# Slot tags of the index-path rotary tiles in the attention scratch pool of a fused DSA/MoBA hybrid layer

A Trainium2 kernel in Tile, reviewed for correctness before it was run.

## The reference

~~~python
import jax, jax.numpy as jnp
from jax import lax
import numpy as np
D_MODEL = 1024
BATCH = 1
SEQ = 256
DEPTH = 1
HEAD_DIM = 64
N_HEADS_DSA = (D_MODEL // 2) // HEAD_DIM
N_HEADS_MOBA = (D_MODEL // 2) // HEAD_DIM
W_DSA = N_HEADS_DSA * HEAD_DIM
W_MOBA = N_HEADS_MOBA * HEAD_DIM
N_IDX_HEADS = 4
IDX_DIM = 64
DSA_TOPK = 256
MOBA_BLOCK = 256
MOBA_TOPK = 3
D_FF = ((8 * D_MODEL // 3 + 255) // 256) * 256
D_PLE = 256
ROPE_THETA = 10000.0
EPS = 1e-6
DSA_Q_BLOCK = 128
MOBA_Q_BLOCK = 16
IN_SPLITS = (W_DSA, HEAD_DIM, HEAD_DIM, N_IDX_HEADS * IDX_DIM, IDX_DIM, N_IDX_HEADS,
             W_MOBA, W_MOBA, W_MOBA)
N_IN = sum(IN_SPLITS)
kernel_name = "hymba_dsa_moba_hybrid_layer"
def rmsnorm(x, g):
    xf = x.astype(jnp.float32)
    y = xf * lax.rsqrt(jnp.mean(xf * xf, axis=-1, keepdims=True) + EPS)
    return (y * g.astype(jnp.float32)).astype(x.dtype)
def layernorm(x, g):
    xf = x.astype(jnp.float32)
    mu = jnp.mean(xf, axis=-1, keepdims=True)
    var = jnp.mean(jnp.square(xf - mu), axis=-1, keepdims=True)
    return ((xf - mu) * lax.rsqrt(var + EPS) * g.astype(jnp.float32)).astype(x.dtype)
def rope(x, pos):
    half = x.shape[-1] // 2
    inv = ROPE_THETA ** (-jnp.arange(half, dtype=jnp.float32) / half)
    ang = pos.astype(jnp.float32)[:, None] * inv[None, :]
    cos = jnp.cos(ang)[:, None, :]
    sin = jnp.sin(ang)[:, None, :]
    x1 = x[..., :half].astype(jnp.float32)
    x2 = x[..., half:].astype(jnp.float32)
    return jnp.concatenate([x1 * cos - x2 * sin, x2 * cos + x1 * sin], axis=-1).astype(x.dtype)
def dsa_attention(q, k, v, q_idx, k_idx, w_idx):
    B, L, H, D = q.shape
    top = min(DSA_TOPK, L // 4)
    n_blocks = L // DSA_Q_BLOCK
    key_pos = jnp.arange(L)
    b_ix = jnp.arange(B)[:, None, None]
    w_s = w_idx.astype(jnp.float32) * (N_IDX_HEADS ** -0.5) * (IDX_DIM ** -0.5)
    scale = D ** -0.5
    def one_block(c):
        t0 = c * DSA_Q_BLOCK
        qb = lax.dynamic_slice_in_dim(q, t0, DSA_Q_BLOCK, axis=1)
        qib = lax.dynamic_slice_in_dim(q_idx, t0, DSA_Q_BLOCK, axis=1)
        wb = lax.dynamic_slice_in_dim(w_s, t0, DSA_Q_BLOCK, axis=1)
        qpos = t0 + jnp.arange(DSA_Q_BLOCK)
        causal = key_pos[None, :] <= qpos[:, None]
        rel = jax.nn.relu(jnp.einsum('bthd,bsd->bths', qib, k_idx).astype(jnp.float32))
        score = jnp.einsum('bth,bths->bts', wb, rel)
        score = jnp.where(causal[None], score, -jnp.inf)
        _, idx = lax.top_k(score, top)
        ks = k[b_ix, idx]
        vs = v[b_ix, idx]
        valid = idx <= qpos[None, :, None]
        logits = jnp.einsum('bthd,btkd->bthk', qb, ks).astype(jnp.float32) * scale
        logits = jnp.where(valid[:, :, None, :], logits, -jnp.inf)
        prob = jax.nn.softmax(logits, axis=-1).astype(v.dtype)
        return jnp.einsum('bthk,btkd->bthd', prob, vs)
    out = lax.map(one_block, jnp.arange(n_blocks))
    return out.transpose(1, 0, 2, 3, 4).reshape(B, L, H, D)
def moba_attention(q, k, v):
    B, L, H, D = q.shape
    nb = -(-L // MOBA_BLOCK)
    pad = nb * MOBA_BLOCK - L
    kp = jnp.pad(k, ((0, 0), (0, pad), (0, 0), (0, 0)))
    vp = jnp.pad(v, ((0, 0), (0, pad), (0, 0), (0, 0)))
    k_blk = kp.reshape(B, nb, MOBA_BLOCK, H, D).transpose(0, 3, 1, 2, 4)
    v_blk = vp.reshape(B, nb, MOBA_BLOCK, H, D).transpose(0, 3, 1, 2, 4)
    k_mean = jnp.mean(k_blk.astype(jnp.float32), axis=3)
    n_sel = min(MOBA_TOPK, nb - 1)
    b_ix = jnp.arange(B)[:, None, None, None]
    h_ix = jnp.arange(H)[None, None, :, None]
    blk_ids = jnp.arange(nb)
    own_off = jnp.arange(MOBA_BLOCK)
    scale = D ** -0.5
    n_chunks = L // MOBA_Q_BLOCK
    def one_chunk(c):
        t0 = c * MOBA_Q_BLOCK
        j = t0 // MOBA_BLOCK
        qb = lax.dynamic_slice_in_dim(q, t0, MOBA_Q_BLOCK, axis=1)
        qpos = t0 + jnp.arange(MOBA_Q_BLOCK)
        k_own = lax.dynamic_slice_in_dim(kp, j * MOBA_BLOCK, MOBA_BLOCK, axis=1)
        v_own = lax.dynamic_slice_in_dim(vp, j * MOBA_BLOCK, MOBA_BLOCK, axis=1)
        own_mask = (j * MOBA_BLOCK + own_off)[None, :] <= qpos[:, None]
        l_own = jnp.einsum('bthd,bshd->bths', qb, k_own).astype(jnp.float32) * scale
        l_own = jnp.where(own_mask[None, :, None, :], l_own, -jnp.inf)
        if n_sel == 0:
            prob = jax.nn.softmax(l_own, axis=-1).astype(v.dtype)
            return jnp.einsum('bths,bshd->bthd', prob, v_own)
        gate = jnp.einsum('bthd,bhnd->bthn', qb.astype(jnp.float32), k_mean)
        gate = jnp.where(blk_ids < j, gate, -jnp.inf)
        _, sel = lax.top_k(gate, n_sel)
        valid = sel < j
        k_sel = k_blk[b_ix, h_ix, sel]
        v_sel = v_blk[b_ix, h_ix, sel]
        l_past = jnp.einsum('bthd,bthnsd->bthns', qb, k_sel).astype(jnp.float32) * scale
        l_past = jnp.where(valid[..., None], l_past, -jnp.inf)
        l_past = l_past.reshape(B, MOBA_Q_BLOCK, H, n_sel * MOBA_BLOCK)
        prob = jax.nn.softmax(jnp.concatenate([l_past, l_own], axis=-1), axis=-1).astype(v.dtype)
        p_past = prob[..., :n_sel * MOBA_BLOCK]
        p_own = prob[..., n_sel * MOBA_BLOCK:]
        v_sel = v_sel.reshape(B, MOBA_Q_BLOCK, H, n_sel * MOBA_BLOCK, D)
        return (jnp.einsum('bthk,bthkd->bthd', p_past, v_sel)
                + jnp.einsum('bths,bshd->bthd', p_own, v_own))
    out = lax.map(one_chunk, jnp.arange(n_chunks))
    return out.transpose(1, 0, 2, 3, 4).reshape(B, L, H, D)
def setup_inputs(seed: int = 0) -> dict:
    key = jax.random.key(seed)
    ks = jax.random.split(key, 16)
    f32 = jnp.float32
    nrm = lambda k, shape, fan_in: jax.random.normal(k, shape, f32) * (fan_in ** -0.5)
    gain = lambda k, n: 1.0 + 0.02 * jax.random.normal(k, (DEPTH, n), f32)
    return {
        "x": jax.random.normal(ks[0], (BATCH, SEQ, D_MODEL), f32),
        "p": jax.random.normal(ks[1], (DEPTH, BATCH, SEQ, D_PLE), f32),
        "g_attn": gain(ks[2], D_MODEL),
        "w_in": nrm(ks[3], (DEPTH, D_MODEL, N_IN), D_MODEL),
        "g_idx_k": gain(ks[4], IDX_DIM),
        "w_out": nrm(ks[5], (DEPTH, W_DSA + W_MOBA, D_MODEL), W_DSA + W_MOBA),
        "g_ffn": gain(ks[6], D_MODEL),
        "w_gate": nrm(ks[7], (DEPTH, D_MODEL, D_FF), D_MODEL),
        "w_up": nrm(ks[8], (DEPTH, D_MODEL, D_FF), D_MODEL),
        "w_down": nrm(ks[9], (DEPTH, D_FF, D_MODEL), D_FF),
        "g_ple": gain(ks[10], D_MODEL),
        "w_ple_gate": nrm(ks[11], (DEPTH, D_MODEL, D_MODEL), D_MODEL),
        "w_ple_proj": nrm(ks[12], (DEPTH, D_PLE, D_MODEL), D_PLE),
        "g_final": 1.0 + 0.02 * jax.random.normal(ks[13], (D_MODEL,), f32),
    }
def reference(x, p, g_attn, w_in, g_idx_k, w_out, g_ffn, w_gate, w_up, w_down,
              g_ple, w_ple_gate, w_ple_proj, g_final):
    B, L, _ = x.shape
    pos = jnp.arange(L)
    offs = [int(o) for o in np.cumsum(IN_SPLITS)[:-1]]
    h = x
    for i in range(DEPTH):
        a = rmsnorm(h, g_attn[i])
        proj = a @ w_in[i]
        qa, ka, va, qi, ki, wi, qb, kb, vb = jnp.split(proj, offs, axis=-1)
        qa = rope(qa.reshape(B, L, N_HEADS_DSA, HEAD_DIM), pos)
        ka = rope(ka.reshape(B, L, 1, HEAD_DIM), pos)[:, :, 0]
        qi = rope(qi.reshape(B, L, N_IDX_HEADS, IDX_DIM), pos)
        ki = rope(layernorm(ki, g_idx_k[i]).reshape(B, L, 1, IDX_DIM), pos)[:, :, 0]
        qb = rope(qb.reshape(B, L, N_HEADS_MOBA, HEAD_DIM), pos)
        kb = rope(kb.reshape(B, L, N_HEADS_MOBA, HEAD_DIM), pos)
        vb = vb.reshape(B, L, N_HEADS_MOBA, HEAD_DIM)
        y_a = dsa_attention(qa, ka, va, qi, ki, wi).reshape(B, L, W_DSA)
        y_b = moba_attention(qb, kb, vb).reshape(B, L, W_MOBA)
        h = h + jnp.concatenate([y_a, y_b], axis=-1) @ w_out[i]
        f = rmsnorm(h, g_ffn[i])
        h = h + (jax.nn.silu(f @ w_gate[i]) * (f @ w_up[i])) @ w_down[i]
        u = rmsnorm(h, g_ple[i])
        h = h + jax.nn.sigmoid(u @ w_ple_gate[i]) * (p[i] @ w_ple_proj[i])
    return rmsnorm(h, g_final)
_drawn_inputs = setup_inputs
def setup_inputs(seed=0):
    import zlib
    import numpy as np
    out = dict(_drawn_inputs(seed))
    spreads = {}
    factors = {'g_attn': 2.886, 'g_idx_k': 4.099, 'g_ffn': 4.084, 'g_ple': 8.0, 'g_final': 2.734}
    for name, (base, spread) in spreads.items():
        noise = np.random.default_rng([zlib.crc32(name.encode()), seed]).standard_normal(out[name].shape)
        drawn = base * np.exp(spread * noise) if base else spread * noise
        out[name] = __import__('jax').numpy.asarray(drawn.astype(out[name].dtype))
    for name, factor in factors.items():
        out[name] = (out[name] * factor).astype(out[name].dtype)
    return out
~~~

## The kernel before

This version deadlocked:

~~~text
DeadlockException: Deadlock detected!
Tile qb0_434 (needed by I-436, InstTensorTensor from kernel.py::263) is waiting for a slot of tag 'r0' of pool 'a2' (bufs=2); all of that tag's slots are held by r0_0_355, r0_1_370.
Tile g3_0_518 (needed by I-528, InstMatmult from kernel.py::252) is waiting for a slot of tag 'acc' of pool 'ps_acc' (bufs=4); all of that tag's slots are held by g1_0_255, g1_1_256, g2_0_446, g2_1_447.
Tile hi10_522 (needed by I-523, InstTensorCopy from kernel.py::101) is waiting for a slot of tag 'hi' of pool 'wp' (bufs=3); all of that tag's slots are held by hi7_419, hi8_450, hi9_479.
Tile raw13_750 (needed by I-751, InstDMACopy from kernel.py::92) is waiting for a slot of tag 'raw' of pool 'wp' (bufs=3); all of that tag's slots are held by raw10_520, raw11_576, raw12_648.
Tile gBfin_1259 (needed by I-1260, InstDMACopy from kernel.py::522) is waiting for a slot of tag 'gB' of pool 'act' (bufs=2); all of that tag's slots are held by gBffn_1255, gBple_1257.
If the tiles on a line above must be live at the same time, raise bufs= for their tag or give some of them another tag.
  line 737, in kernel: with _tile.TileContext(nc) as tc:
~~~

~~~python
from contextlib import ExitStack
import concourse.bass as bass
import concourse.tile as tile
from concourse import mybir
from concourse.masks import make_identity
from concourse._compat import with_exitstack
F32 = mybir.dt.float32
F32R = mybir.dt.float32r
BF16 = mybir.dt.bfloat16
I32 = mybir.dt.int32
AF = mybir.ActivationFunctionType
ALU = mybir.AluOpType
AX = mybir.AxisListType
P = 128
D = 1024
KD = D // P
NT = 2
DFF = 2816
KF = DFF // P
NQ = 512
EPS = 1e-6
BIG = 1e30
NEG = -3.0e38
SENT = -3.3e38
TOPK = 64
LOOK = 3
WARM = 36
NS = 2
W0 = 452
AW = 1 + 256 + W0
URG = 100
IN_GROUPS = [(512, 964), (964, 1476), (1476, 1988), (1988, 2500), (0, 512)]
FF_BLOCKS = [(b * NQ, min(NQ, DFF - b * NQ)) for b in range((DFF + NQ - 1) // NQ)]
def _chunks():
    out = []
    order = [(1, k, 1) for k in range(NS)] + [(1, k, 2) for k in range(NS, KD, 2)]
    order += [(g, k, 4) for g in range(2, 5) for k in (0, 4)]
    out += [(f"g{g}", k, nk, IN_GROUPS[g][1] - IN_GROUPS[g][0], "w_in", IN_GROUPS[g][0]) for g, k, nk in order]
    out.append(("pp", 0, 2, D, "w_ple_proj", 0))
    out += [("wo", k0, 2, D, "w_out", 0) for k0 in (4, 6, 0, 2)]
    for b, (f0, fw) in enumerate(FF_BLOCKS):
        out += [(f"f{b}_{j}", k0, 4, fw, w, f0) for j, w in enumerate(("w_gate", "w_up")) for k0 in (0, 4)]
    out += [("wd", k0, 2, D, "w_down", 0) for k0 in range(0, KF, 2)]
    out += [(f"pg{c}", k0, 4, NQ, "w_ple_gate", c * NQ) for c in range(2) for k0 in (0, 4)]
    return out
CHUNKS = _chunks()
@with_exitstack
def layer_kernel(
    ctx: ExitStack,
    tc: tile.TileContext,
    xa: bass.AP,
    x: bass.AP,
    pT: bass.AP,
    w: bass.AP,
    g_k: bass.AP,
    g_ffn: bass.AP,
    g_ple: bass.AP,
    g_fin: bass.AP,
    cs: bass.AP,
    out: bass.AP,
):
    nc = tc.nc
    ctx.enter_context(tc.manual_schedule(engines={mybir.EngineType.PE}))
    cst = ctx.enter_context(tc.tile_pool(name="cst", bufs=1))
    wp = ctx.enter_context(tc.tile_pool(name="wp", bufs=3))
    act = ctx.enter_context(tc.tile_pool(name="act", bufs=1))
    sm = ctx.enter_context(tc.tile_pool(name="sm", bufs=2))
    ps_acc = ctx.enter_context(tc.tile_pool(name="ps_acc", bufs=4, space=bass.MemoryType.PSUM))
    ps_aux = ctx.enter_context(tc.tile_pool(name="ps_aux", bufs=4, space=bass.MemoryType.PSUM))
    def acc(name):
        return ps_acc.tile([P, NQ], F32, tag="acc", name=name)
    def aux(name):
        return ps_aux.tile([P, NQ], F32, tag="aux", name=name)
    chunks, off = [], 0
    for kind, k0, nk, width, _, _ in CHUNKS:
        n = P * nk * width
        chunks.append((kind, k0, w[off : off + n].rearrange("(p n) -> p n", p=P), nk, width))
        off += n
    index = {(c[0], c[1]): i for i, c in enumerate(chunks)}
    ready = {}
    state = {"hi": 0, "lo": 0}
    tiles = {}
    def load(upto):
        while state["hi"] <= min(upto, len(chunks) - 1):
            i = state["hi"]
            kind, k0, src, nk, cw = chunks[i]
            n = nk * cw
            if nk == 1:
                raw = a2.tile([P, n], F32, tag="pr", name=f"raw{i}", bufs=4)
            else:
                raw = wp.tile([P, 2048], F32, tag="raw", name=f"raw{i}")
            nc.sync.dma_start(raw[:, :n], src)
            if i == len(chunks) - 1:
                hi = state["ff"].tile([P, 2048], F32R, tag="hidH", name=f"hi{i}", bufs=1)
            elif nk == 1:
                hi = a2.tile([P, n], F32R, tag="rt2", name=f"hi{i}")
            else:
                hi = wp.tile([P, 2048], F32R, tag="hi", name=f"hi{i}")
            step = cw * max(1, min(nk, 1024 // cw))
            for o in range(0, n, step):
                nc.scalar.copy(hi[:, o : o + step], raw[:, o : o + step])
            tiles[i] = (raw, hi)
            state["hi"] += 1
    def split(upto):
        load(upto)
        while state["lo"] <= min(upto, len(chunks) - 1):
            i = state["lo"]
            kind, k0, src, nk, cw = chunks[i]
            n = nk * cw
            raw, hi = tiles.pop(i)
            if i == len(chunks) - 1:
                lo = state["ff"].tile([P, 2048], F32R, tag="hidL", name=f"lo{i}", bufs=1)
            elif nk == 1:
                lo = a2.tile([P, n], F32R, tag="r0", name=f"lo{i}")
            else:
                lo = wp.tile([P, 2048], F32R, tag="lo", name=f"lo{i}")
            step = cw * max(1, min(nk, 1024 // cw))
            for o in range(0, n, step):
                e = o + step
                nc.vector.tensor_tensor(
                    lo[:, o:e], raw[:, o:e], hi[:, o:e].bitcast(F32), op=ALU.subtract
                )
            ready[i] = (
                hi[:, :n].rearrange("p (k w) -> p k w", k=nk),
                lo[:, :n].rearrange("p (k w) -> p k w", k=nk),
            )
            state["lo"] += 1
    def need(kind, k0):
        i = index[(kind, k0)]
        load(i + LOOK)
        split(i)
        return ready[i]
    def mm3(ps, aH, aL, wH, wL, start, stop):
        nc.tensor.matmul(ps, aH, wH, start=start, stop=False)
        nc.tensor.matmul(ps, aH, wL, start=False, stop=False)
        nc.tensor.matmul(ps, aL, wH, start=False, stop=stop)
    def urgent():
        return tc.high_priority(offset=URG)
    def tsl(t):
        return slice(t * P, (t + 1) * P)
    def rsqrt(m, n, name):
        y = sm.tile([P, n], F32, tag=f"rs_y{n}", name=f"{name}_y", bufs=6)
        i = sm.tile([P, n], I32, tag=f"rs_i{n}", name=f"{name}_i")
        a = sm.tile([P, n], F32, tag=f"rs_a{n}", name=f"{name}_a")
        h = sm.tile([P, n], F32, tag=f"rs_h{n}", name=f"{name}_h")
        nc.vector.tensor_scalar(i, m.bitcast(I32), 1, None, op0=ALU.arith_shift_right)
        nc.vector.tensor_scalar(y.bitcast(I32), i, -1.0, float(0x5F3759DF), op0=ALU.mult, op1=ALU.add)
        nc.vector.tensor_scalar(h, m, -0.5, None, op0=ALU.mult)
        for _ in range(3):
            if n == 1:
                nc.vector.scalar_tensor_tensor(a, y, h, y, op0=ALU.mult, op1=ALU.mult)
            else:
                nc.vector.tensor_tensor(a, y, y, op=ALU.mult)
                nc.vector.tensor_tensor(a, a, h, op=ALU.mult)
            nc.vector.scalar_tensor_tensor(y, a, 1.5, y, op0=ALU.add, op1=ALU.mult)
        return y
    actx = ExitStack()
    at = actx.enter_context(tc.tile_pool(name="at", bufs=1))
    a2 = actx.enter_context(tc.tile_pool(name="a2", bufs=2))
    wz = wp.tile([P, P], BF16, tag="pTr", name="wz", bufs=1)
    nc.vector.memset(wz, 0.0)
    wps = aux("warm")
    for i in range(WARM):
        nc.tensor.matmul(wps[:, :P], wz, wz, start=i == 0, stop=i == WARM - 1)
    XH = act.tile([P, KD, 256], F32R, tag="XH", name="XH")
    XL = act.tile([P, KD, 256], F32R, tag="XL", name="XL")
    g0 = {}
    pair = {}
    def load_a(k):
        if k < NS:
            raw = a2.tile([P, AW], F32, tag="pT", name=f"a{k}", bufs=2)
            hi = a2.tile([P, W0], F32R, tag="lg", name=f"ahi{k}")
            lo = a2.tile([P, W0], F32R, tag="rel", name=f"alo{k}")
        else:
            if k % 2 == 0:
                pair["raw"] = wp.tile([P, 2048], F32, tag="raw", name=f"a{k}")
                pair["hi"] = wp.tile([P, 2048], F32R, tag="hi", name=f"ahi{k}")
                pair["lo"] = wp.tile([P, 2048], F32R, tag="lo", name=f"alo{k}")
            j = k % 2
            raw = pair["raw"][:, j * AW : (j + 1) * AW]
            hi = pair["hi"][:, j * W0 : (j + 1) * W0]
            lo = pair["lo"][:, j * W0 : (j + 1) * W0]
        nc.sync.dma_start(raw, xa[k * P * AW : (k + 1) * P * AW].rearrange("(p n) -> p n", p=P))
        gain, xk, wk = raw[:, 0:1], raw[:, 1:257], raw[:, 257:AW]
        nc.scalar.activation(XH[:, k, :], xk, AF.Copy, scale=gain)
        if k == 0:
            nc.vector.tensor_copy(hi, wk)
        else:
            nc.scalar.copy(hi, wk)
        nc.vector.scalar_tensor_tensor(
            XL[:, k, :], xk, gain, XH[:, k, :].bitcast(F32), op0=ALU.mult, op1=ALU.subtract
        )
        nc.vector.tensor_tensor(lo, wk, hi.bitcast(F32), op=ALU.subtract)
        g0[k] = (hi, lo)
    for k in range(KD):
        load_a(k)
        if k < NS:
            split(k)
    split(NS + 2)
    h = act.tile([P, NT, D], F32, tag="h", name="h")
    nc.sync.dma_start(h, x)
    cst_cs = cst.tile([P, NT, P], F32, tag="cs", name="cst_cs")
    nc.sync.dma_start(cst_cs, cs)
    gk = cst.tile([P, 64], F32, tag="gk", name="gk")
    nc.sync.dma_start(gk, g_k.partition_broadcast(P))
    mm = sm.tile([P, 2 * NT], F32, tag="mm", name="mm")
    m_x = mm[:, 0:NT]
    ssx = sm.tile([P, NT], F32, tag="ssx", name="ssx")
    for t in range(NT):
        junk = wp.tile([P, D], BF16, tag="pTr", name=f"junk{t}", bufs=1)
        nc.scalar.activation(junk, h[:, t, :], AF.Square, accum_out=ssx[:, t : t + 1])
    load(NS + 3)
    ident = cst.tile([P, P], F32, tag="ident", name="ident")
    make_identity(nc, ident)
    ones = cst.tile([P, 1], F32, tag="ones", name="ones")
    nc.gpsimd.memset(ones, 1.0)
    with actx:
        cadd = at.tile([P, 256], F32, tag="cadd", name="cadd")
        init = at.tile([P, 256], F32, tag="init", name="init")
        for tl, fill in ((cadd, BIG), (init, NEG)):
            nc.gpsimd.memset(tl, 0.0)
            nc.gpsimd.affine_select(
                out=tl[:, P:256], in_=tl[:, P:256], pattern=[[-1, P]], compare_op=ALU.is_ge,
                fill=fill, base=0, channel_multiplier=1,
            )
        kcs = at.tile([P, NT, P], F32, tag="kcs", name="kcs")
        qcs = at.tile([P, NT, P], F32, tag="qcs", name="qcs")
        yH = act.tile([P, KD, 256], F32R, tag="yH", name="yH")
        yL = act.tile([P, KD, 256], F32R, tag="yL", name="yL")
        idxT = at.tile([P, 4, 256], F32, tag="idxT", name="idxT")
        qbT = at.tile([P, 4, 256], F32, tag="qbT", name="qbT")
        kbT = at.tile([P, 4, 256], F32, tag="kbT", name="kbT")
        qaT = at.tile([P, 4, 256], F32, tag="qaT", name="qaT")
        va = at.tile([P, NT, 64], F32, tag="va", name="va")
        vb = at.tile([P, NT, NQ], F32, tag="vb", name="vb")
        w4 = at.tile([P, NT, 4], F32, tag="w4", name="w4")
        dmask = at.tile([P, NT, 256], F32, tag="dmask", name="dmask")
        plan = {}
        def tick(*key):
            for f in plan.pop(key, ()):
                f()
        def piece(g, pss, k, ts):
            if g == 0:
                (wH, wL), r = g0[k], slice(None)
            else:
                c0 = max(c[1] for c in chunks if c[0] == f"g{g}" and c[1] <= k)
                wH, wL = need(f"g{g}", c0)
                wH, wL = wH[:, k - c0, :], wL[:, k - c0, :]
            width = wH.shape[1]
            for n, (aT, wT) in enumerate(((XH, wH), (XL, wH), (XH, wL)) if len(ts) > 1 else ((XH, wH), (XH, wL), (XL, wH))):
                for t in ts:
                    nc.tensor.matmul(
                        pss[t][:, :width], aT[:, k, tsl(t)], wT,
                        start=k == 0 and n == 0, stop=k == KD - 1 and n == 2,
                    )
        def group(g, pss, first=0):
            for i in range(first, KD):
                for k in (i - i % 2, i - i % 2 + 1):
                    piece(g, pss, k, (i % 2,))
                tick(f"g{g}", i)
        def rope(dst, src, tab, nh, name):
            t2 = a2.tile([P, 8, 64], F32, tag="rt2", name=f"{name}_t2")
            nc.vector.tensor_tensor(dst, src, tab[:, 0:64].unsqueeze(1).to_broadcast([P, nh, 64]), op=ALU.mult)
            nc.vector.tensor_tensor(
                t2[:, :nh, 0:32], src[:, :, 32:64], tab[:, 64:96].unsqueeze(1).to_broadcast([P, nh, 32]), op=ALU.mult
            )
            nc.vector.tensor_tensor(
                t2[:, :nh, 32:64], src[:, :, 0:32], tab[:, 96:128].unsqueeze(1).to_broadcast([P, nh, 32]), op=ALU.mult
            )
            nc.vector.tensor_tensor(dst, dst, t2[:, :nh, :], op=ALU.add)
        r0s = {}
        rxk = {}
        def evac_g0(pss):
            mv = sm.tile([P, NT, 2], F32, tag="mv", name="mv", bufs=1)
            for t in range(NT):
                st = sm.tile([P, 6], F32, tag="st", name=f"st{t}")
                nc.vector.bn_stats(st, pss[t][:, 384:448])
                nc.vector.bn_aggr(mv[:, t, :], st)
            nc.vector.tensor_scalar(m_x, ssx, 1.0 / D, EPS, op0=ALU.mult, op1=ALU.add)
            nc.vector.scalar_tensor_tensor(mm[:, NT : 2 * NT], m_x, EPS, mv[:, :, 1], op0=ALU.mult, op1=ALU.add)
            rr = rsqrt(mm, 2 * NT, "rx")
            rx, sk = rr[:, 0:NT], rr[:, NT : 2 * NT]
            rq = sm.tile([P, NT], F32, tag="rq", name="rq", bufs=1)
            nc.vector.tensor_scalar(rq, rx, -0.125, None, op0=ALU.mult)
            rxk["rx"] = rx
            for t in range(NT):
                nc.scalar.activation(kcs[:, t, :], cst_cs[:, t, :], AF.Copy, scale=rx[:, t : t + 1])
            for t in range(NT):
                nc.scalar.activation(qcs[:, t, :], cst_cs[:, t, :], AF.Copy, scale=rq[:, t : t + 1])
                nc.scalar.activation(va[:, t, :], pss[t][:, 64:128], AF.Copy, scale=rx[:, t : t + 1])
                nc.vector.tensor_scalar(
                    w4[:, t, :], pss[t][:, 448:452], rx[:, t : t + 1], 0.0625, op0=ALU.mult, op1=ALU.mult
                )
            for t in range(NT):
                r0 = a2.tile([P, 8, 64], F32, tag="r0", name=f"r0_{t}")
                kn = sm.tile([P, 64], F32, tag="kn", name=f"kn{t}")
                nc.vector.tensor_scalar(
                    kn, pss[t][:, 384:448], mv[:, t, 0:1], sk[:, t : t + 1], op0=ALU.subtract, op1=ALU.mult
                )
                nc.vector.tensor_tensor(kn, kn, gk, op=ALU.mult)
                rope(r0[:, 6:8, :], kn.unsqueeze(1).to_broadcast([P, 2, 64]), cst_cs[:, t, :], 2, f"ki{t}")
                rope(r0[:, 0:6, :], pss[t][:, 0:384].rearrange("p (h d) -> p h d", d=64), kcs[:, t, :], 6, f"r0{t}")
                nc.vector.tensor_copy(r0[:, 1, :], r0[:, 0, :])
                r0s[t] = r0
        def transpose4(src, dstT, t, name):
            pt = aux(name)
            for b in range(4):
                nc.tensor.transpose(pt[:, b * P : (b + 1) * P], src[:, b * P : (b + 1) * P], ident)
            with urgent():
                nc.scalar.copy(dstT[:, :, tsl(t)], pt.rearrange("p (b n) -> p b n", b=4))
        def tp_idx(t):
            transpose4(r0s[t].rearrange("p h d -> p (h d)"), idxT, t, f"tidx{t}")
        ropes = {}
        def evac_rope(g, pss, tabs, name):
            for t in range(NT):
                r = a2.tile([P, 8, 64], F32, tag="r0", name=f"{name}{t}")
                rope(r, pss[t].rearrange("p (h d) -> p h d", d=64), tabs[:, t, :], 8, f"{name}{t}")
                ropes[(g, t)] = r
        def tp_rope(g, t, dstT):
            transpose4(ropes[(g, t)].rearrange("p h d -> p (h d)"), dstT, t, f"tr{g}{t}")
        scores = {}
        def qk_idx(t):
            n = (t + 1) * P
            s = scores[t] = a2.tile([P, 256], F32, tag="score", name=f"score{t}")
            off = 256 - n
            rels = []
            for e in range(2):
                ps = aux(f"qki{t}_{e}")
                r = slice(64 * e, 64 * e + 64)
                for i in range(2):
                    nc.tensor.matmul(
                        ps[:, i * n : (i + 1) * n], idxT[r, 1 + i, tsl(t)], idxT[r, 3, 0:n], start=True, stop=True
                    )
                rel = a2.tile([P, NQ], F32, tag="rel", name=f"rel{t}_{e}")
                nc.scalar.activation(rel[:, : 2 * n], ps[:, : 2 * n], AF.Relu)
                rels.append(rel)
            for hd in range(4):
                i = hd // 2
                prev = init[:, off:256] if hd == 0 else s[:, :n]
                nc.vector.scalar_tensor_tensor(
                    s[:, :n], rels[hd % 2][:, i * n : (i + 1) * n], w4[:, t, hd : hd + 1], prev, op0=ALU.mult, op1=ALU.add
                )
        def topk(t):
            n = (t + 1) * P
            off = 256 - n
            s = scores[t]
            m8 = sm.tile([P, 8], F32, tag="m8", name=f"m8_{t}")
            for _ in range(TOPK // 8):
                nc.vector.max(m8, s[:, :n])
                nc.vector.match_replace(s[:, :n], m8, s[:, :n], SENT)
            nc.vector.tensor_scalar(dmask[:, t, :n], s[:, :n], -3.2e38, BIG, op0=ALU.is_gt, op1=ALU.mult)
            nc.vector.tensor_tensor(dmask[:, t, :n], dmask[:, t, :n], cadd[:, off:256], op=ALU.max)
        class Unit:
            def __init__(self, kind, t, h0):
                self.kind, self.t, self.h0 = kind, t, h0
                self.n = (t + 1) * P
                self.nb = NQ // self.n
                self.name = f"{kind}{t}{h0}"
            def qk(self):
                t, n, nb = self.t, self.n, self.nb
                nh = 2 * nb
                pss = [aux(f"qk_{self.name}{e}") for e in range(2)]
                for i in range(nb):
                    for e in range(2):
                        r = slice(64 * e, 64 * e + 64)
                        pair = self.h0 // 2 + i
                        if self.kind == "a":
                            q, k = qaT[r, pair, tsl(t)], idxT[r, 0, 0:n]
                        else:
                            q, k = qbT[r, pair, tsl(t)], kbT[r, pair, 0:n]
                        nc.tensor.matmul(pss[e][:, i * n : (i + 1) * n], q, k, start=True, stop=True)
                mask = dmask[:, t, :n] if self.kind == "a" else cadd[:, 256 - n : 256]
                self.pr = []
                mn = sm.tile([P, 8], F32, tag="mn", name=f"mn_{self.name}", bufs=3)
                su = sm.tile([P, 8], F32, tag="su", name=f"su_{self.name}", bufs=3)
                rc = sm.tile([P, 8], F32, tag="rc", name=f"rc_{self.name}", bufs=3)
                for e in range(2):
                    ps = pss[e]
                    lg = a2.tile([P, NQ], F32, tag="lg", name=f"lg_{self.name}{e}")
                    pr = a2.tile([P, NQ], F32, tag="pr", name=f"pr_{self.name}{e}", bufs=4)
                    for i in range(nb):
                        sl = slice(i * n, (i + 1) * n)
                        j = e * nb + i
                        nc.vector.tensor_tensor_reduce(
                            lg[:, sl], ps[:, sl], mask, 1.0, 3.0e38, ALU.add, ALU.min, mn[:, j : j + 1]
                        )
                    for i in range(nb):
                        sl = slice(i * n, (i + 1) * n)
                        j = e * nb + i
                        nc.scalar.activation(
                            pr[:, sl], lg[:, sl], AF.Exp, bias=mn[:, j : j + 1], scale=-1.0, accum_out=su[:, j : j + 1]
                        )
                    je = slice(e * nb, (e + 1) * nb)
                    nc.vector.reciprocal(rc[:, je], su[:, je])
                    p3 = pr.rearrange("p (i n) -> p i n", i=nb)
                    nc.vector.tensor_tensor(p3, p3, rc[:, je].unsqueeze(2).to_broadcast([P, nb, n]), op=ALU.mult)
                    self.pr.append(pr)
                self.pT = a2.tile([P, 2, NQ], F32, tag="pT", name=f"pT_{self.name}", bufs=2)
            def tp(self, e):
                pt = aux(f"pt_{self.name}{e}")
                for b in range(4):
                    nc.tensor.transpose(pt[:, b * P : (b + 1) * P], self.pr[e][:, b * P : (b + 1) * P], ident)
                with urgent():
                    nc.scalar.copy(self.pT[:, e, :], pt)
            def pv(self):
                t, nb = self.t, self.nb
                ns = t + 1
                pv = aux(f"pv_{self.name}")
                for i in range(nb):
                    for s in range(ns):
                        for e in range(2):
                            hd = self.h0 + 2 * i + e
                            v = va[:, s, :] if self.kind == "a" else vb[:, s, hd * 64 : (hd + 1) * 64]
                            b = i * ns + s
                            nc.tensor.matmul(
                                pv[64 * e : 64 * e + 64, i * P : (i + 1) * P],
                                v, self.pT[:, e, b * P : (b + 1) * P], start=s == 0, stop=s == ns - 1,
                            )
                k0 = (0 if self.kind == "a" else 4) + self.h0 // 2
                src = pv[:, : nb * P].rearrange("p (k n) -> p k n", k=nb)
                with urgent():
                    nc.scalar.copy(yH[:, k0 : k0 + nb, tsl(t)], src)
                    nc.vector.tensor_tensor(
                        yL[:, k0 : k0 + nb, tsl(t)], src, yH[:, k0 : k0 + nb, tsl(t)].bitcast(F32), op=ALU.subtract
                    )
        B = [Unit("b", t, h0) for t, h0 in ((0, 0), (1, 0), (1, 4))]
        A = [Unit("a", t, h0) for t, h0 in ((0, 0), (1, 0), (1, 4))]
        def at_tick(key, *fs):
            plan.setdefault(key, []).extend(fs)
        def tp(u, e):
            return lambda: u.tp(e)
        at_tick(("g3", 0), lambda: tp_idx(0))
        at_tick(("g3", 1), lambda: tp_idx(1))
        at_tick(("g3", 2), lambda: tp_rope(1, 0, qbT))
        at_tick(("g3", 3), lambda: tp_rope(1, 1, qbT))
        at_tick(("g3", 4), lambda: qk_idx(0))
        at_tick(("g3", 5), lambda: qk_idx(1))
        at_tick(("g3", 7), lambda: tp_rope(2, 0, kbT))
        at_tick(("g4", 0), lambda: tp_rope(2, 1, kbT))
        at_tick(("g4", 1), B[0].qk)
        at_tick(("g4", 3), B[1].qk)
        at_tick(("g4", 5), tp(B[0], 0))
        at_tick(("g4", 6), tp(B[0], 1))
        at_tick(("g4", 6), B[2].qk)
        at_tick(("g4", 7), lambda: topk(0), B[0].pv)
        at_tick(("pp", 0), tp(B[1], 0))
        at_tick(("pp", 0), lambda: topk(1))
        at_tick(("pp", 1), tp(B[1], 1))
        at_tick(("pp", 2), B[1].pv, tp(B[2], 0))
        at_tick(("pp", 3), tp(B[2], 1), lambda: tp_rope(4, 0, qaT))
        at_tick(("wb", 0), B[2].pv, lambda: tp_rope(4, 1, qaT))
        at_tick(("wb", 0), A[0].qk)
        at_tick(("wb", 2), A[1].qk)
        at_tick(("wb", 3), tp(A[0], 0))
        at_tick(("wb", 4), tp(A[0], 1))
        at_tick(("wb", 5), A[0].pv, A[2].qk)
        at_tick(("wb", 6), tp(A[1], 0))
        at_tick(("wb", 7), tp(A[1], 1))
        at_tick(("wa", 0), A[1].pv, tp(A[2], 0))
        at_tick(("wa", 1), tp(A[2], 1))
        at_tick(("wa", 2), A[2].pv)
        p0 = [aux(f"g0_{t}") for t in range(NT)]
        p1 = [acc(f"g1_{t}") for t in range(NT)]
        for k in range(KD):
            piece(0, p0, k, range(NT))
            if k < NS:
                piece(1, p1, k, range(NT))
        split(NS + 3)
        evac_g0(p0)
        split(NS + 4)
        group(1, p1, NS)
        rx = rxk["rx"]
        evac_rope(1, p1, qcs, "qb")
        p2 = [acc(f"g2_{t}") for t in range(NT)]
        group(2, p2)
        evac_rope(2, p2, kcs, "kb")
        p3 = [acc(f"g3_{t}") for t in range(NT)]
        group(3, p3)
        for t in range(NT):
            nc.scalar.activation(vb[:, t, :], p3[t], AF.Copy, scale=rx[:, t : t + 1])
        p4 = [acc(f"g4_{t}") for t in range(NT)]
        group(4, p4)
        evac_rope(4, p4, qcs, "qa")
        pp = act.tile([P, NT, D], F32, tag="pp", name="pp")
        pTr = wp.tile([P, 512], F32, tag="pTr", name="pTr", bufs=1)
        pTH = wp.tile([P, 2, 256], F32R, tag="pTH", name="pTH", bufs=1)
        pTL = wp.tile([P, 2, 256], F32R, tag="pTL", name="pTL", bufs=1)
        nc.sync.dma_start(pTr, pT)
        nc.scalar.copy(pTH.rearrange("p k n -> p (k n)"), pTr)
        nc.vector.tensor_tensor(
            pTL.rearrange("p k n -> p (k n)"), pTr, pTH.rearrange("p k n -> p (k n)").bitcast(F32), op=ALU.subtract
        )
        for t in range(NT):
            for c in range(2):
                ps = acc(f"pp{t}{c}")
                wH, wL = need("pp", 0)
                cc = slice(c * NQ, (c + 1) * NQ)
                for k in range(2):
                    mm3(ps, pTH[:, k, tsl(t)], pTL[:, k, tsl(t)], wH[:, k, cc], wL[:, k, cc], k == 0, k == 1)
                nc.scalar.copy(pp[:, t, cc], ps)
                tick("pp", 2 * t + c)
        po = {(t, c): acc(f"wo{t}{c}") for t in range(NT) for c in range(2)}
        def wo_mms(kk, t, c):
            wH, wL = need("wo", kk - kk % 2)
            cc = slice(c * NQ, (c + 1) * NQ)
            mm3(po[(t, c)], yH[:, kk, tsl(t)], yL[:, kk, tsl(t)], wH[:, kk % 2, cc], wL[:, kk % 2, cc], kk == 4, kk == 3)
        for kk in (4, 5, 6, 7):
            for t in range(NT):
                for c in range(2):
                    wo_mms(kk, t, c)
                tick("wb", 2 * (kk - 4) + t)
        i = 0
        for c in range(2):
            for kk in range(4):
                wo_mms(kk, 0, c)
                if kk % 2:
                    tick("wa", i)
                    i += 1
    gB = {}
    for nm, g in (("ffn", g_ffn), ("ple", g_ple), ("fin", g_fin)):
        gB[nm] = act.tile([P, D], F32, tag="gB", name=f"gB{nm}", bufs=2)
        nc.sync.dma_start(gB[nm], g.partition_broadcast(P))
    ff = state["ff"] = ctx.enter_context(tc.tile_pool(name="ff", bufs=2))
    hgs = {}
    def pre(t, c, g, ps):
        cc = slice(c * NQ, (c + 1) * NQ)
        with urgent():
            nc.vector.tensor_tensor(h[:, t, cc], h[:, t, cc], ps, op=ALU.add)
        hg = act.tile([P, NQ], F32, tag="hg", name=f"hg_{g}{t}{c}", bufs=3)
        with urgent():
            nc.vector.tensor_tensor(hg, h[:, t, cc], gB[g][:, cc], op=ALU.mult)
        hgs[(t, c)] = hg
    def trn(t, c, XHn, XLn, name):
        hg = hgs[(t, c)]
        pt = aux(f"ht_{name}{t}{c}")
        for b in range(4):
            nc.tensor.transpose(pt[:, b * P : (b + 1) * P], hg[:, b * P : (b + 1) * P], ident)
        pv = pt.rearrange("p (b n) -> p b n", b=4)
        kk = slice(4 * c, 4 * c + 4)
        with urgent():
            nc.scalar.copy(XHn[:, kk, tsl(t)], pv)
            nc.vector.tensor_tensor(XLn[:, kk, tsl(t)], pv, XHn[:, kk, tsl(t)].bitcast(F32), op=ALU.subtract)
    FH = act.tile([P, KD, 256], F32R, tag="XH", name="FH")
    FL = act.tile([P, KD, 256], F32R, tag="XL", name="FL")
    for c in range(2):
        pre(0, c, "ffn", po[(0, c)])
    for kk in range(4):
        wo_mms(kk, 1, 0)
    trn(0, 0, FH, FL, "f")
    pre(1, 0, "ffn", po[(1, 0)])
    for kk in range(4):
        wo_mms(kk, 1, 1)
        if kk == 1:
            trn(0, 1, FH, FL, "f")
    pre(1, 1, "ffn", po[(1, 1)])
    def rstd_h(t, name):
        s1 = sm.tile([P, 1], F32, tag="ss1", name=f"ss_{name}{t}")
        m1 = sm.tile([P, 1], F32, tag="m1", name=f"m_{name}{t}")
        sqt = ff.tile([P, D], BF16, tag="sqt", name=f"sq_{name}{t}", bufs=1)
        nc.scalar.activation(sqt, h[:, t, :], AF.Square, accum_out=s1)
        nc.vector.tensor_scalar(m1, s1, 1.0 / D, EPS, op0=ALU.mult, op1=ALU.add)
        return rsqrt(m1, 1, f"{name}{t}")
    hidH = ff.tile([P, KF, 256], F32R, tag="hidH", name="hidH", bufs=1)
    hidL = ff.tile([P, KF, 256], F32R, tag="hidL", name="hidL", bufs=1)
    rf = {0: rstd_h(0, "f")}
    def hid_T(b, t, hid, w):
        nb = w // P
        pt = aux(f"hidt{b}{t}")
        for i in range(nb):
            nc.tensor.transpose(pt[:, i * P : (i + 1) * P], hid[:, i * P : (i + 1) * P], ident)
        pv = pt[:, :w].rearrange("p (b n) -> p b n", b=nb)
        kk = slice(4 * b, 4 * b + nb)
        nc.scalar.copy(hidH[:, kk, tsl(t)], pv)
        nc.vector.tensor_tensor(hidL[:, kk, tsl(t)], pv, hidH[:, kk, tsl(t)].bitcast(F32), op=ALU.subtract)
    pend = []
    for b, (f0, w) in enumerate(FF_BLOCKS):
        pgu = {}
        for j in range(2):
            for t in range(NT):
                ps = acc(f"ff{b}{t}{j}")
                for k in range(KD):
                    wH, wL = need(f"f{b}_{j}", k - k % 4)
                    mm3(
                        ps[:, :w], FH[:, k, tsl(t)], FL[:, k, tsl(t)], wH[:, k % 4, :], wL[:, k % 4, :],
                        k == 0, k == KD - 1,
                    )
                    if (b, j, t) == (0, 0, 0) and k in (4, 7):
                        trn(1, int(k == 7), FH, FL, "f")
                pgu[(j, t)] = ps
                if b == 0 and (j, t) == (0, 0):
                    rf[1] = rstd_h(1, "f")
                if pend:
                    hid_T(*pend.pop(0))
                if j == 0:
                    sg = ff.tile([P, NQ], F32, tag="sg", name=f"sg{b}{t}", bufs=3)
                    nc.scalar.activation(sg[:, :w], ps[:, :w], AF.Silu, scale=rf[t])
                    pgu[("s", t)] = sg
                else:
                    hid = ff.tile([P, NQ], F32, tag="hid", name=f"hid{b}{t}", bufs=3)
                    nc.vector.scalar_tensor_tensor(
                        hid[:, :w], ps[:, :w], rf[t], pgu[("s", t)][:, :w], op0=ALU.mult, op1=ALU.mult
                    )
                    pend.append((b, t, hid, w))
    pd = {(t, c): acc(f"wd{t}{c}") for t in range(NT) for c in range(2)}
    TAILK = KF - 4
    def wd_mms(k, t, c):
        wH, wL = need("wd", k - k % 2)
        cc = slice(c * NQ, (c + 1) * NQ)
        mm3(pd[(t, c)], hidH[:, k, tsl(t)], hidL[:, k, tsl(t)], wH[:, k % 2, cc], wL[:, k % 2, cc], k == 0, k == KF - 1)
    for k in range(TAILK):
        for t in range(NT):
            for c in range(2):
                wd_mms(k, t, c)
        if k == 4:
            hid_T(*pend.pop(0))
    UH = act.tile([P, KD, 256], F32R, tag="XH", name="UH")
    UL = act.tile([P, KD, 256], F32R, tag="XL", name="UL")
    for t in range(NT):
        for c in range(2):
            for k in range(TAILK, KF):
                wd_mms(k, t, c)
                if (t, c, k) == (1, 1, TAILK + 1):
                    trn(0, 1, UH, UL, "u")
            pre(t, c, "ple", pd[(t, c)])
            if (t, c) == (1, 0):
                trn(0, 0, UH, UL, "u")
    ru = {0: rstd_h(0, "u")}
    def ple_mms(t, c, ps, o, w, hook=None):
        for k in range(KD):
            wH, wL = need(f"pg{c}", k - k % 4)
            mm3(
                ps[:, :w], UH[:, k, tsl(t)], UL[:, k, tsl(t)], wH[:, k % 4, o : o + w], wL[:, k % 4, o : o + w],
                k == 0, k == KD - 1,
            )
            if hook:
                hook(k)
    def ple_evac(t, f0, w, ps, prev):
        cc = slice(f0, f0 + w)
        sg = ff.tile([P, NQ], F32, tag="sg", name=f"sgp{t}{f0}", bufs=3)
        nc.scalar.activation(sg[:, :w], ps[:, :w], AF.Sigmoid, scale=ru[t])
        nc.vector.tensor_tensor(sg[:, :w], sg[:, :w], pp[:, t, cc], op=ALU.mult)
        nc.vector.tensor_tensor(h[:, t, cc], h[:, t, cc], sg[:, :w], op=ALU.add)
        sqt = ff.tile([P, NQ], F32, tag="hid", name=f"sq_o{t}{f0}", bufs=3)
        s3 = sm.tile([P, 1], F32, tag="s3", name=f"s3{t}{f0}")
        if prev is None:
            nc.scalar.activation(sqt[:, :w], h[:, t, cc], AF.Square, accum_out=s3)
        else:
            nc.vector.tensor_tensor_reduce(
                sqt[:, :w], h[:, t, cc], h[:, t, cc], 1.0, prev, ALU.mult, ALU.add, s3
            )
        if not (t == 1 and f0 >= NQ):
            nc.gpsimd.tensor_tensor(h[:, t, cc], h[:, t, cc], gB["fin"][:, cc], op=ALU.mult)
        return s3
    def hook(k):
        if k in (4, 7):
            trn(1, int(k == 7), UH, UL, "u")
    eps = cst.tile([P, 1], F32, tag="eps", name="eps")
    nc.gpsimd.memset(eps, EPS)
    ps = acc("pg00")
    ple_mms(0, 0, ps, 0, NQ, hook)
    ru[1] = rstd_h(1, "u")
    sp = ple_evac(0, 0, NQ, ps, None)
    ps = acc("pg01")
    ple_mms(0, 1, ps, 0, NQ)
    sp = ple_evac(0, NQ, NQ, ps, sp)
    s0 = sp
    ps = acc("pg10")
    ple_mms(1, 0, ps, 0, NQ)
    with tc.manual_schedule(engines={mybir.EngineType.PE, mybir.EngineType.Activation, mybir.EngineType.DVE}):
        sp = ple_evac(1, 0, NQ, ps, None)
        m = sm.tile([P, 1], F32, tag="m3", name="m30")
        nc.vector.tensor_scalar(m, s0, 1.0 / D, EPS, op0=ALU.mult, op1=ALU.add)
        r = rsqrt(m, 1, "o0")
        for j in range(2):
            ps = acc(f"pg11{j}")
            ple_mms(1, 1, ps, j * 256, 256)
            sp = ple_evac(1, NQ + j * 256, 256, ps, sp)
            if j == 0:
                for a in (0, NQ):
                    nc.scalar.activation(h[:, 0, a : a + NQ], h[:, 0, a : a + NQ], AF.Copy, scale=r)
                    nc.sync.dma_start(out[tsl(0), a : a + NQ], h[:, 0, a : a + NQ])
        rt = sm.tile([P, 1], F32, tag="m3", name="rt")
        nc.scalar.activation(rt, sp, AF.Sqrt, bias=eps, scale=1.0 / D)
        r = sm.tile([P, 1], F32, tag="m3r", name="r1")
        nc.vector.reciprocal(r, rt)
        nc.vector.scalar_tensor_tensor(h[:, 1, NQ:], h[:, 1, NQ:], r, gB["fin"][:, NQ:], op0=ALU.mult, op1=ALU.mult)
        nc.sync.dma_start(out[tsl(1), NQ:], h[:, 1, NQ:])
        nc.scalar.activation(h[:, 1, :NQ], h[:, 1, :NQ], AF.Copy, scale=r)
        nc.scalar.dma_start(out[tsl(1), :NQ], h[:, 1, :NQ])
_INS = ["xa", "x", "pT", "w", "g_k", "g_ffn", "g_ple", "g_fin", "cs"]
_OUTS = [((256, D), "float32")]
def _tables():
    import numpy as np
    inv = (np.float64(10000.0) ** (-np.arange(32) / 32)).astype(np.float32)
    ang = (np.arange(256, dtype=np.float32)[:, None] * inv[None, :]).astype(np.float64)
    c, s = np.cos(ang).astype(np.float32), np.sin(ang).astype(np.float32)
    tab = np.concatenate([c, c, -s, s], axis=1)
    return np.ascontiguousarray(tab.reshape(2, P, P).transpose(1, 0, 2))
def _pack(inputs):
    import numpy as np
    a = {k: np.asarray(v) for k, v in inputs.items()}
    def rows(w):
        return np.ascontiguousarray(w.reshape(-1, P, w.shape[-1]).transpose(1, 0, 2))
    xT = a["x"][0].T.reshape(KD, P, 256)
    gT = a["g_attn"][0].reshape(KD, P, 1)
    w0 = a["w_in"][0][:, IN_GROUPS[0][0] : IN_GROUPS[0][1]].reshape(KD, P, W0)
    flat = [
        rows(a[name][0][k0 * P : (k0 + nk) * P, c0 : c0 + width]).ravel() for _, k0, nk, width, name, c0 in CHUNKS
    ]
    return {
        "xa": np.ascontiguousarray(np.concatenate([gT, xT, w0], axis=2)).ravel(),
        "x": rows(a["x"][0]),
        "pT": rows(np.ascontiguousarray(a["p"][0, 0].T)).reshape(P, -1),
        "w": np.concatenate(flat),
        "g_k": a["g_idx_k"][0],
        "g_ffn": a["g_ffn"][0],
        "g_ple": a["g_ple"][0],
        "g_fin": a["g_final"],
        "cs": _tables(),
    }
def kernel(**inputs):
    import numpy as _np
    import concourse.bacc as _bacc
    import concourse.tile as _tile
    from concourse import mybir as _mybir
    from concourse.bass_utils import run_bass_kernel_spmd as _run
    packed = _pack(inputs)
    nc = _bacc.Bacc("TRN2", target_bir_lowering=False, num_devices=1)
    arrays, args = {}, []
    for name in _INS:
        a = _np.ascontiguousarray(packed[name])
        arrays[f"in_{name}_dram"] = a
        args.append(nc.dram_tensor(f"in_{name}_dram", a.shape, _mybir.dt.from_np(a.dtype), kind="ExternalInput").ap())
    for i, (shape, dtype) in enumerate(_OUTS):
        dt = _mybir.dt.from_np(_np.dtype(dtype))
        args.append(nc.dram_tensor(f"out_{i}_dram", shape, dt, kind="ExternalOutput").ap())
    with _tile.TileContext(nc) as tc:
        layer_kernel(tc, *args)
    r = _run(nc, [arrays], core_ids=[0])
    return r.results[0]["out_0_dram"].reshape(1, 256, D)
~~~

## The change

The layer runs projection, two attention kinds, FFN and a gated embedding on one core, with the PE queue in hand-written order and split fp32r matmuls. The change gives the two group-0 rotary tiles their own tag `ri`, apart from the `r0` tag of the later `qb`, `kb` and `qa` tiles. The group-1 evacuation can then write `qb0` and `qb1` while the group-0 tiles wait for their transposes inside group 3, so accumulators free up in the order the PE needs them.

~~~diff
--- before.py
+++ after.py
@@ -291,9 +291,9 @@
                 nc.vector.tensor_scalar(
                     w4[:, t, :], pss[t][:, 448:452], rx[:, t : t + 1], 0.0625, op0=ALU.mult, op1=ALU.mult
                 )
             for t in range(NT):
-                r0 = a2.tile([P, 8, 64], F32, tag="r0", name=f"r0_{t}")
+                r0 = a2.tile([P, 8, 64], F32, tag="ri", name=f"r0_{t}")
                 kn = sm.tile([P, 64], F32, tag="kn", name=f"kn{t}")
                 nc.vector.tensor_scalar(
                     kn, pss[t][:, 384:448], mv[:, t, 0:1], sk[:, t : t + 1], op0=ALU.subtract, op1=ALU.mult
                 )
~~~

## The check

The check is the build for the chip, then a run in the instruction-level simulator with its race detector on. The run must end, and the outputs must be finite and agree with the reference within bounds. The ways it can end:

A. it passes
B. a data race: two accesses to the same memory (SBUF, PSUM or DRAM) that nothing orders, a PSUM bank conflict among them
C. a semaphore race: a wait that different increments can meet, or an increment or clear that is not ordered with a wait and can change what the wait sees
D. deadlock or hang: instructions wait on each other for ever, whether the build finds the cycle, the simulator stops, or the run times out
E. NaN or inf turns up in an output or on the way
F. wrong values: finite, but they differ from the reference by more than the check allows
G. a read of memory that was never written or still holds another tile's data, or an access out of bounds
H. the build refuses the kernel: no space, an operand or instruction that the hardware rules do not allow, or a check of the builder such as low-precision accumulation
I. the chip stops the program with an error

## The review, before the run

**Old cycle.** `r0_0` and `r0_1` live until `tp_idx`, placed at `("g3", 0)` and `("g3", 1)`. `qb0` needed one of their slots. `g3_0` needed an `acc` slot that only the `qb` evacuation of `g1` frees. With `tag="ri"`, `qb0` and `qb1` take the slots of `lo0` and `lo1`, which the group-1 matmuls of k=0,1 release. This cycle is gone.

**Later `r0` users.** `kb0` and `kb1` need the `qb` slots, freed by `tp_rope(1, t)` at g3 ticks 2 and 3. `g3` uses the accumulators of `g1`, so it can start. `g4` needs the accumulators of `g2`, freed by the `kb` ropes before group 4. `qa0` and `qa1` need the `kb` slots, freed at `("g3", 7)` and `("g4", 0)`. No cycle.

**Other tags.**
- `pr` (4): B0 and B1 fill it. B2.qk follows B0's last transpose in tick `("g4", 6)`, A0 follows B1's, A1 follows B2's and A2 follows A0's. Safe.
- `pT` (2): B2's first write is at `("pp", 2)`, after `B[0].pv` at `("g4", 7)`. Safe.
- `aux` (4) holds, among others, two `qk` banks per unit and short-lived transposes. `acc` (4) rotates through g1 to g4, pp, then wo. Likely safe.
- The old report's waits on `hi10`, `raw13` and `gBfin` follow from the stalled PE.

**Ordering and numerics.** The edit adds no access, so tile dependencies order the same readers and writers. `r0[:, 0:6]`, `r0[:, 6:8]` and the copy into head 1 cover the tile before its transpose. The negated logits with `ALU.min`, `exp(mn - lg)`, the 0.0625 index scale and the 64-element selection match the reference. The `pv` halves lie in different PSUM quadrants.

**SBUF space: least trust.** The heavy tag sharing (`raw` in `pr`, `lo` in `r0`, `ahi` in `lg`) points to a full memory. Bytes per partition, with tiles padded to 32 B:
- `cst`: 1024 + 256 + 512 + 2·32 = 1856.
- `wp`: `raw`, `hi` and `lo` at 3·8192 each, plus `pTr`, `pTH` and `pTL` at 2048 each = 79872.
- `act`: `XH`, `XL`, `h`, `yH`, `yL`, `pp` and `gB` (2·4096) at 8192 each, plus `hg` 3·2048 = 63488.
- `sm`: about 53 padded small slots plus `kn` 2·256 = 2208.
- `at`: `cadd`, `init`, `kcs`, `qcs` 4096; four transposed tensors 16384; `va` 512; `vb` 4096; `w4` 32; `dmask` 2048 = 27168.
- `a2` before: `pr` 8192, `pT` 8192, `lg`, `rel`, `rt2` and `r0` 4096 each, `score` 2048 = 34816.

All six pools are open together inside `with actx:`. The old report shows `gBffn` and `gBple` holding slots while `a2` was still in use, so late tags of `act` do not borrow `a2`'s space.

The total before is 209408. The SBUF page of the Trainium skill gives 224 KiB active less 16 KiB of descriptor scratch, which is 212992, so 3584 were left. `ri` adds 2·[8·64·4] = 4096, giving 213504, which is 512 over. Counting only slots that ever receive a tile (`rs_y4` has 6 slots for one tile) saves about 384 and still misses by 128.

Only unpadded small tiles would let it fit, by a few hundred bytes. The margin is thin, but the count points to a refusal for space. The later `ff` pool (59392) fits in the region that `at` and `a2` leave.

Chances: A 0.26, B 0.01, C 0.01, D 0.07, E 0.01, F 0.03, G 0.01, H 0.59, I 0.01.

Forecast: H

## The result

The version was refused by the build.

~~~text
ValueError: Not enough space for pool "a2" with 38 kb per partition, max_allocated=0 in MemoryType.SB. There was 37.34375 kb per partition left
  Pool allocated at kernel.py:159
  line 738, in kernel: layer_kernel(tc, *args)
~~~

## The repair

A later version passed the same check. Against the failing version:

~~~diff
--- before.py
+++ after.py
@@ -230,7 +230,7 @@
         idxT = at.tile([P, 4, 256], F32, tag="idxT", name="idxT")
         qbT = at.tile([P, 4, 256], F32, tag="qbT", name="qbT")
         kbT = at.tile([P, 4, 256], F32, tag="kbT", name="kbT")
-        qaT = at.tile([P, 4, 256], F32, tag="qaT", name="qaT")
+        r0b = at.tile([P, NT, 8, 64], F32, tag="qaT", name="r0b")
         va = at.tile([P, NT, 64], F32, tag="va", name="va")
         vb = at.tile([P, NT, NQ], F32, tag="vb", name="vb")
         w4 = at.tile([P, NT, 4], F32, tag="w4", name="w4")
@@ -292,7 +292,7 @@
                     w4[:, t, :], pss[t][:, 448:452], rx[:, t : t + 1], 0.0625, op0=ALU.mult, op1=ALU.mult
                 )
             for t in range(NT):
-                r0 = a2.tile([P, 8, 64], F32, tag="ri", name=f"r0_{t}")
+                r0 = r0b[:, t, :, :]
                 kn = sm.tile([P, 64], F32, tag="kn", name=f"kn{t}")
                 nc.vector.tensor_scalar(
                     kn, pss[t][:, 384:448], mv[:, t, 0:1], sk[:, t : t + 1], op0=ALU.subtract, op1=ALU.mult
@@ -479,6 +479,7 @@
         for t in range(NT):
             nc.scalar.activation(vb[:, t, :], p3[t], AF.Copy, scale=rx[:, t : t + 1])
         p4 = [acc(f"g4_{t}") for t in range(NT)]
+        qaT = at.tile([P, 4, 256], F32, tag="qaT", name="qaT")
         group(4, p4)
         evac_rope(4, p4, qcs, "qa")
         pp = act.tile([P, NT, D], F32, tag="pp", name="pp")
~~~

## Which parts matter

Each of these was run through the same check:

- only the part of the repair at lines 482 to 482 (from `group(4, p4)`) of the failing version: was refused by the build, as before
- the repair without its part at lines 295 to 295 (from `r0 = a2.tile([P, 8, 64], F32, tag="ri", name=f"r0_{t}")`) of the failing version: was refused by the build, as before

## Why

**The fault.** The changed line `r0 = a2.tile([P, 8, 64], F32, tag="ri", name=f"r0_{t}")` gives pool `a2` a new tag. A tag owns its own slots, and the pool is opened with `bufs=2`. One tile takes 8·64·4 = 2048 bytes per partition, so `ri` adds 4096 bytes.

The other tags of `a2` add up as follows:
- `pr`, four slots of 2048: 8192.
- `pT`, two slots of 4096, set by its largest tile, `pT_…` of `[P, 2, NQ]`: 8192.
- `lg`, `rel`, `rt2` and `r0`, two slots of 2048 each: 16384.
- `score`, two slots of 1024: 2048.

That is 34816 bytes, or 34 KiB. With `ri` it is 38912 bytes, exactly the "38 kb per partition" of the message. The message leaves 37.34375 kb, which is 38240 bytes. The pool is 672 bytes too large. Without `ri` it fits with 3424 bytes to spare.

**When it shows.** The error is raised inside `layer_kernel(tc, *args)`. The earlier deadlock was reported at `with _tile.TileContext(nc) as tc:`. The failing build therefore gives no report on slots, and it does not itself show whether the old cycle was gone.

**What the old cycle needed.** In code order, `r0_0` and `r0_1` are written in `evac_g0(p0)`. `qb0` is first written later, in `evac_rope(1, p1, qcs, "qb")`. The group-0 tiles are last read later still, by `tp_idx` at ticks `("g3", 0)` and `("g3", 1)`. Under one tag, `qb0` waits for a slot that `r0_0` and `r0_1` hold until those ticks. On the PE, the matmuls into `g3_0` come before the ticks. They wait for an `acc` slot, and `g1` keeps its slots until the `qb` ropes have read it. Separate storage for the group-0 tiles breaks this cycle, so the idea of the change was sound. Its price was the 4096 bytes.

**The repair.** The line `r0 = r0b[:, t, :, :]` removes tag `ri`, and `a2` returns to 34 KiB. The run of the repair without this part was refused as before, so the repair needs this line.

`r0b = at.tile([P, NT, 8, 64], F32, tag="qaT", name="r0b")` supplies the storage. It takes 2·8·64·4 = 4096 bytes, the same as `qaT` at 4·256·4, and shares its single slot. Pool `at` does not grow.

The sharing holds in time. `r0b` is written in `evac_g0` and last read at `("g3", 1)`. `qaT` is first written by `tp_rope(4, 0, qaT)` at `("pp", 3)`.

The new `qaT` line before `group(4, p4)` recreates the tile that the first hunk replaced. Alone it leaves `ri` in place, and that run was refused as before. It frees no space; it goes with the first hunk, because `Unit.qk` and the `tp_rope(4, …)` ticks still use `qaT`. The hunk that creates `r0b` was not run alone.

This is a cure: the group-0 tiles keep storage apart from `r0` and no bytes are added. The repaired version passed the whole check, so no cycle remained there.

**Not settled.** The message names neither the builder's total nor the sizes of the other pools. It is not shown whether tag `ri` in a slightly smaller layout would have scheduled without a deadlock.

## On a chip

The build stops, so no program reaches a chip. The limit stands for real memory: the SBUF page of the Trainium skill gives 224 KiB active per partition, about 208 KiB usable after the DMA-descriptor scratch. Which bytes the 672 extra ones would have fallen on is not shown.

## The review in hindsight

The forecast was right, and for the right reason. The deciding step was "`ri` adds 2·[8·64·4] = 4096", added to a total over all six open pools and set against 212992. With "`a2` before: … = 34816" it gives 38912 bytes for the pool, exactly the 38 kb of the message. Treating the heavy tag sharing as a sign of a full memory led to the right place.

The remainder was slightly off. The review had 3584 bytes free before the change and 512 bytes of excess. The message gives 3424 and 672, so 160 bytes outside `a2` were not counted if the builder's limit is the 212992 used there. The true excess is larger than the review's, so both the 512 and the hedged "still misses by 128" understated it; whether the builder counts slots that no tile uses is not shown. The 0.26 left on a pass rested on that thin margin.

The slot walk over the old cycle was not tested by this run, which ended earlier.

## What to carry to other kernels

A new tag is a new allocation of `bufs` slots of its largest tile. When a tag is split to break a slot deadlock, add the bytes to its pool, and set the sum of all pools open at the same time against the memory before trusting the change. In a nearly full memory, look first for a same-sized tile whose first write comes after the last read of the tile to be moved, and check whether sharing its slot closes a new cycle of waits. Here that removed the contention without adding a byte.
